# A change to a kernel

A Trainium2 kernel in raw Bass. Each change is traced through the code before it is run; then its result is given, and at the end why.

## The inputs

From the reference program:

~~~python
D_MODEL = 1024
BATCH = 1
SEQ = 128
DEPTH = 1
DEC_BATCH = 1
DEC_SEQ = 512
PAST_LEN = 128
GRID_W = 64
HEAD_DIM = 64
NA_HEADS = D_MODEL // (2 * HEAD_DIM)
DIFF_HEADS = D_MODEL // (4 * HEAD_DIM)
NA_WIDTH = NA_HEADS * HEAD_DIM
DIFF_WIDTH = DIFF_HEADS * 2 * HEAD_DIM
MIX_WIDTH = NA_WIDTH + DIFF_WIDTH
QKV_WIDTH = 3 * NA_WIDTH + 3 * DIFF_WIDTH
NA_WIN_H = 8
NA_WIN_W = 16
N_EXPERTS = 16
EC_CAPACITY_FACTOR = 2
D_FF = int(math.ceil(8 * D_MODEL / 3 / 128)) * 128
ROPE_THETA = 10000.0
Q_BLOCK = 128
NORM_EPS = 1e-5
NEG_INF = -1e30
DEEPNORM_ALPHA = (2.0 * DEPTH) ** 0.25
DEEPNORM_BETA = (8.0 * DEPTH) ** -0.25
kernel_name = "hybrid_na_diffattn_ec_moe_dit_step"
~~~

The reference program's inputs, by name, type and shape:

~~~text
x_prompt: float32 [1, 128, 1024]
x_sample: float32 [1, 512, 1024]
cache_na_k: float32 [1, 1, 8, 128, 64]
cache_na_v: float32 [1, 1, 8, 128, 64]
cache_diff_k: float32 [1, 1, 4, 2, 128, 64]
cache_diff_v: float32 [1, 1, 4, 128, 128]
c: float32 [1, 1024]
c_ctx: float32 [1024]
w_ada: float32 [1, 1024, 6144]
b_ada: float32 [1, 6144]
w_in: float32 [1, 1024, 3072]
w_out: float32 [1, 1024, 1024]
na_rel_bias: float32 [1, 8, 15, 31]
lambda_q1: float32 [1, 64]
lambda_k1: float32 [1, 64]
lambda_q2: float32 [1, 64]
lambda_k2: float32 [1, 64]
subln_g: float32 [1, 128]
ln1_g: float32 [1, 1024]
ln1_b: float32 [1, 1024]
ln2_g: float32 [1, 1024]
ln2_b: float32 [1, 1024]
w_router: float32 [1, 1024, 16]
w_gate: float32 [1, 16, 1024, 2816]
w_up: float32 [1, 16, 1024, 2816]
w_down: float32 [1, 16, 2816, 1024]
~~~

## The kernel

This version passes the check below. Parts that the changes do not touch are left out, as marked.

~~~python
import math
from contextlib import ExitStack
import numpy as np
import concourse.bass as bass
# ... lines 5 to 10 stand in the diff
D = 1024
KT = D // P
CTX = 128
LAT = 512
TOK = CTX + LAT
TT = TOK // P
GRID = 64
ROWS = LAT // GRID
HD = 64
GROUPS = 4
WIN_H, WIN_W = 8, 16
DR = 2 * WIN_H - 1
DC = 2 * WIN_W - 1
BX = DR + 1
E = 16
# ... lines 26 to 38 stand in the diff
PER_PAIR = 2 * 3 * NC_F
EXPERT_CHUNKS = E * 3 * NC_F
PAIRS = E // 2
ALPHA = 2.0 ** 0.25
# ... lines 43 to 45 left out
NEG = -1e30
PRIMED = 1
class Tally:
    def __init__(self, sem):
        self.sem, self.base, self.i, self.per, self.k = sem, 0, None, 0, 0
# ... lines 51 to 67 left out
def build(nc, a):
    ctx = ExitStack()
    with ctx:
# ... lines 71 to 87 stand in the diff
        iota1 = take(CAP_L)
        subg = take(P)
        lam_s = take(8)
        cosT = take(LAT)
# ... lines 92 to 99 left out
        rms = take(3 * 20).rearrange("p (c n) -> p c n", c=3)
        xT = take(KT * TOK).rearrange("p (k t) -> p k t", k=KT)
# ... lines 102 to 158 stand in the diff
        tokens_landed = sem("tokens_landed")
        landed = [sem(f"chunk_landed{i}") for i in range(RING)]
        chunk_used = sem("chunk_used")
# ... lines 162 to 166 left out
        def issue(eng, n):
            if n >= RING:
                eng.wait_ge(chunk_used, n - RING + 1)
            src = chunk_source(n) if n < FIRST_EXPERT_CHUNK else a["w_exp"][n - FIRST_EXPERT_CHUNK]
            eng.dma_start(ring[:, n % RING, :], src).then_inc(landed[n % RING], 16)
        def arrived(eng, n):
            eng.wait_ge(landed[n % RING], 16 * (n // RING + 1))
        def chain(ins):
            ins.then_inc(dve_own.sem, 1)
            dve_own.k += 1
            nc.vector.wait_ge(dve_own.sem, dve_own.value())
        def layer_norm(eng, x, var_sem, std_sem, t):
            for c in range(2):
                chain(eng.bn_stats(bnst[:, c, :], x[:, c * 512:(c + 1) * 512]))
            chain(eng.bn_aggr(bnag[:, 0:2], bnst))
            eng.tensor_scalar(bnag[:, 1:2], bnag[:, 1:2], EPS, None, ALU.add).then_inc(var_sem, 1)
            eng.wait_ge(std_sem, t + 1)
            chain(eng.reciprocal(bnag[:, 3:4], bnag[:, 2:3]))
            chain(eng.tensor_scalar(x, x, bnag[:, 0:1], bnag[:, 3:4], ALU.subtract, ALU.mult))
# ... lines 186 to 190 left out
        o_done = sem("o_done")
        k_stored = sem("k_stored")
# ... lines 193 to 198 stand in the diff
        tab_copied = sem("tab_copied")
        tab_stored = sem("tab_stored")
# ... lines 201 to 203 left out
        gates_stored = sem("gates_stored")
        h_done = sem("h_done")
        CK = 4
# ... lines 207 to 210 left out
        with nc.Block() as block:
            @block.sync
            def _(eng):
                for primed in (v_ready, negmax_ready, o_ready, p_ready, pt_copied, o_done, k_stored, v_stored,
                               scat_ready, scat_added):
                    eng.sem_inc(primed, PRIMED)
                for dst, name in CONSTS:
                    eng.dma_start(dst, a[name]).then_inc(const_landed, 16)
                eng.dma_start(colhot[0:DC], a["colhot"]).then_inc(const_landed, 16)
                eng.wait_ge(rpb_zero, 1)
                eng.dma_start(rpbT[0:DC, 0:2 * GROUPS * DR], a["rpbT"].rearrange("c h r -> c (h r)")).then_inc(const_landed, 16)
                eng.dma_start(lam_in, a["lambdas"].partition_broadcast(P)).then_inc(const_landed, 16)
                eng.dma_start(subg, a["subln_g"].partition_broadcast(P)).then_inc(const_landed, 16)
                for n in range(RING):
                    issue(eng, n)
                eng.dma_start(xT, a["xT"]).then_inc(tokens_landed, 16)
                for n in range(RING, ADA_CHUNKS + RING):
                    issue(eng, n)
            @block.gpsimd
            def _(eng):
                eng.memset(rpbT, 0.0).then_inc(rpb_zero, 1)
                eng.wait_ge(tab_copied, 2 * GRID // CK)
                for g in range(GROUPS):
                    eng.dma_start(bias_scratch[g], tables[:, 2 * g:2 * g + 2].rearrange("p h x c -> p (h x c)")
# ... lines 235 to 245 stand in the diff
                eng.wait_ge(const_landed, 16 * n_const)
                eng.wait_ge(wide_zero, 1)
                eng.activation(silu_w[:, :, 0:2], silu_c, ACT.Silu).then_inc(silu_done, 1)
                eng.wait_ge(mod_done, 1)
                eng.wait_ge(tokens_landed, 16)
                for k in range(0, KT, 2):
                    for v, t0, t1 in ((0, 0, CTX), (1, CTX, TOK)):
                        eng.activation(xT[:, k, t0:t1], xT[:, k, t0:t1], ACT.Identity,
                                       bias=modT[:, 0, k, v:v + 1], scale=modT[:, 1, k, v:v + 1]
                                       ).then_inc(h_done, 1)
            @block.tensor
            def _(eng):
# ... lines 258 to 268 left out
                for n in range(ADA_CHUNKS):
                    arrived(eng, n)
                    if n >= 4:
                        eng.wait_ge(ada_added, n - 3)
# ... lines 273 to 279 stand in the diff
            def _(eng):
                eng.wait_ge(const_landed, 16 * n_const)
                eng.memset(silu_w.rearrange("p k v -> p (k v)"), 0.0).then_inc(wide_zero, 1)
                chain(eng.memset(tables.rearrange("p h x c -> p (h x c)"), 0.0))
                for b in range(GRID // CK):
                    eng.wait_ge(tab_ready, b + 1)
                    for half in range(2):
                        p0 = 64 * half
                        src = ps[p0:p0 + 64, b % 4, :].rearrange("p (c n) -> p c n", c=CK)[:, :, 0:2 * GROUPS * DR]
                        dst = tables[p0:p0 + 64, :, half:half + DR, b * CK:(b + 1) * CK]
                        m = mask[p0:p0 + 64, b * CK:(b + 1) * CK].unsqueeze(1).unsqueeze(1)
                        eng.tensor_tensor(dst, src.rearrange("p c (h r) -> p h r c", r=DR),
                                          m.broadcast_to([64, 2 * GROUPS, DR, CK]), ALU.add).then_inc(tab_copied, 1)
                for m in range(2):
                    chain(eng.tensor_tensor_reduce(lam_tmp, lam_in[:, 2 * m, :], lam_in[:, 2 * m + 1, :], 1.0, 0.0,
                                                   ALU.mult, ALU.add, lam_s[:, m:m + 1]))
# ... lines 296 to 302 stand in the diff
                eng.wait_ge(ada_added, ADA_CHUNKS)
                for m in (1, 4):
                    ins = eng.tensor_scalar(modT[:, m], modT[:, m], 1.0, None, ALU.add)
# ... lines 306 to 310 left out
                for k in range(1, KT, 2):
# ... lines 312 to 317 stand in the diff
        bias_landed = sem("bias_landed")
# ... lines 319 to 331 left out
        with nc.Block() as block:
            @block.sync
            def _(eng):
# ... lines 335 to 398 left out
                    def turn(u):
                        kind, h, t, n, steps = U[u]
                        if kind == "na":
                            eng.wait_ge(p_ready, i * S_STEPS + steps[0] + 1 + PRIMED)
                        else:
                            eng.wait_ge(a_ready, i * TT + t + 1)
                        if u >= 1:
                            eng.wait_ge(pt_copied, i * NU + u + PRIMED)
                        for c in range(n // P):
                            mm = eng.transpose(ps[:, 4 + c // 4, (c % 4) * P:(c % 4 + 1) * P],
                                               Pb[:, steps[0] % 4, c * P:(c + 1) * P], ident)
                        mm.then_inc(pt_ready, 1)
# ... lines 411 to 468 left out
            def _(eng):
# ... lines 470 to 474 left out
                with eng.Fori(0, GROUPS) as i:
# ... lines 476 to 481 left out
                    for n, x in enumerate((qdf, kdf)):
# ... lines 483 to 488 left out
                        if n == 0:
                            for p0, x2 in ((0, qdfm[0]), (64, qdfm[1])):
                                eng.tensor_copy(x2[p0:p0 + 64, 0:CTX], x[p0:p0 + 64, 0:CTX])
                                ins = eng.tensor_tensor(x2[p0:p0 + 64, CTX:TOK], lat[p0:p0 + 64], tmp[p0:p0 + 64], ALU.add)
# ... lines 493 to 514 left out
                    def combine(u):
                        kind, h, t, n, steps = U[u]
                        s0, s1 = steps[0], steps[-1]
# ... lines 518 to 526 left out
                    def outputs(u):
                        kind, h, t, n, steps = U[u]
                        eng.wait_ge(o_ready, i * NU + u + 1 + PRIMED)
                        w = HD if kind == "na" else 2 * HD
                        off = 64 * h if kind == "na" else LAT
                        eng.tensor_scalar(O[:, t, bass.ds(i * P + off, w)], ps[:, 6 + u % 2, h * HD:h * HD + w], rec[:, u, 0:1],
                                          None, ALU.mult).then_inc(o_done, 1)
                    for k in range(NU + 2):
# ... lines 535 to 537 left out
                            combine(k - 1)
# ... lines 539 to 544 stand in the diff
        o_scaled = sem("o_scaled")
# ... lines 546 to 558 left out
        afft_ready = sem("afft_ready")
# ... lines 560 to 573 stand in the diff
                    issue(eng, n)
                eng.wait_ge(x1_done, TT)
                eng.dma_start(lnG, a["ln2_g"].partition_broadcast(P)).then_inc(route_landed, 16)
                eng.dma_start(lnB, a["ln2_b"].partition_broadcast(P)).then_inc(route_landed, 16)
            @block.tensor
            def _(eng):
# ... lines 580 to 613 left out
                for t in range(TT):
                    mm = eng.transpose(ps[0:E, t // 4, (t % 4) * P:(t % 4 + 1) * P], aff[:, t, :], ident)
                mm.then_inc(afft_ready, 1)
                eng.wait_ge(rank_done, 1)
# ... lines 618 to 627 stand in the diff
                eng.activation(rms[:, 1, :], rms[:, 0, :], ACT.Sqrt).then_inc(rms_rt, 1)
                for t in range(TT):
# ... lines 630 to 632 left out
                    eng.activation(OT.rearrange("p k t -> p (k t)"), ps[:, 0:2, :].rearrange("p b n -> p (b n)"),
                                   ACT.Copy).then_inc(ot_copied, 1)
                    eng.wait_ge(var_ready, t + 1)
                    eng.activation(bnag[:, 2:3], bnag[:, 1:2], ACT.Sqrt).then_inc(std_ready, 1)
                for t in range(TT):
# ... lines 638 to 641 left out
                    for k in range(KT):
                        ins = eng.activation(h2T[:, k, :], ps[:, 4 + k // 4, (k % 4) * P:(k % 4 + 1) * P], ACT.Identity,
                                             bias=modT[:, 3, k, v:v + 1], scale=modT[:, 4, k, v:v + 1])
# ... lines 645 to 652 stand in the diff
                for t in range(TT):
                    for h in range(GROUPS):
                        part = O[:, t, LAT + h * P:LAT + (h + 1) * P]
                        ins = eng.tensor_tensor_reduce(scr[:, 0:P], part, part, 1.0 / P, EPS, ALU.mult, ALU.add,
# ... lines 657 to 665 left out
                for t in range(TT):
                    for h in range(GROUPS):
                        part = O[:, t, LAT + h * P:LAT + (h + 1) * P]
                        ins = eng.scalar_tensor_tensor(out=part, in0=part, scalar=rms[:, 2, n:n + 1], in1=subg,
# ... lines 670 to 673 left out
                for t in range(TT):
# ... lines 675 to 682 left out
                    ins = eng.scalar_tensor_tensor(out=x1[:, t, :], in0=x1[:, t, :], scalar=ALPHA, in1=scr,
# ... lines 684 to 711 left out
                eng.tensor_tensor(rank[0:E], work[0:E], picked[0:E], ALU.mult).then_inc(rank_done, 1)
                eng.wait_ge(pos_ready, 1)
                chain(eng.tensor_copy(pos, ps[:, 2, 0:TT * E].rearrange("p (t e) -> p t e", t=TT)))
# ... lines 715 to 740 stand in the diff
                with eng.Fori(0, rounds) as r:
                    for m in range(RING):
                        n = first + m
                        eng.wait_ge(chunk_used, r * RING + (n - RING + 1))
                        eng.dma_start(ring[:, n % RING, :], a["w_exp"][r * RING + (n - FIRST_EXPERT_CHUNK)]
# ... lines 746 to 913 stand in the diff
    j = np.arange(P)
    rot = np.zeros((P, P), np.float32)
# ... lines 916 to 921 left out
    half = HD // 2
# ... lines 923 to 929 left out
    c0 = np.clip(w - WIN_W // 2, 0, GRID - WIN_W)
    inside = (w[None, :] >= c0[:, None]) & (w[None, :] < c0[:, None] + WIN_W)
    mask = np.where(inside, 0.0, NEG).astype(np.float32)
    x = np.arange(P)
    hot = (x[None, :] == (GRID + WIN_W - 1) - np.arange(DC)[:, None]).astype(np.float32)
    return {
# ... lines 936 to 940 left out
        "iota1": np.tile(np.arange(1, CAP_L + 1, dtype=np.float32), (P, 1)),
        "colhot": hot,
    }
def kernel(**inputs):
# ... lines 945 to 947 left out
    def rows_to_chunks(w, cols):
        return w.reshape(KT, P, -1, cols).transpose(2, 1, 0, 3)
    tokens = np.concatenate([x["x_prompt"][0], x["x_sample"][0]], axis=0)
# ... lines 951 to 961 stand in the diff
    v_df = x["cache_diff_v"][0, 0]
# ... lines 963 to 998 left out
~~~

## The check

Each version is built for the chip and then run in the instruction-level simulator with its race detector on. The run must end, and the outputs must be finite and agree with the reference within bounds. A version can fail by a data race, a semaphore race, a deadlock, NaN or inf, wrong values, a read of memory that it has not written, or a refusal by the build. The simulator fills memory that was never written with NaN and refuses most reads of bytes that still belong to an earlier tile.

## Change 1, to the kernel above

~~~diff
--- before.py
+++ after.py
@@ -5,6 +5,7 @@
 from concourse import mybir
 from concourse.alu_op_type import AluOpType as ALU
 F32 = mybir.dt.float32
+F32R = mybir.dt.float32r
 ACT = mybir.ActivationFunctionType
 AX_X = mybir.AxisListType.X
 P = 128
@@ -26,13 +27,14 @@
 CAP_L = 2 * LAT // E
 CAP_C = 2 * CTX // E
 CAP = CAP_L + CAP_C
-CAPW = 96
+STREAM = 96
+SPLIT_PRIMED = 2
 FF = 2816
 FT = FF // P
 CW = 2048
 FPC = 2
 NC_F = FT // FPC
-RING = 11
+RING = 6
 ADA_CHUNKS = 24
 OUT_CHUNKS = 4
 FIRST_EXPERT_CHUNK = ADA_CHUNKS + OUT_CHUNKS
@@ -71,17 +73,14 @@
         def sem(name):
             return ctx.enter_context(nc.semaphore(name))
         ring = ctx.enter_context(nc.sbuf_tensor("ring", [P, RING, CW], F32))
-        ARENA = 30600
-        arena = ctx.enter_context(nc.sbuf_tensor("arena", [P, ARENA], F32))
         ps = ctx.enter_context(nc.psum_tensor("ps", [P, 8, 512], F32))
         bias_scratch = nc.dram_tensor("bias_scratch", [GROUPS, P, 2 * BX * GRID], F32, kind="Internal").ap()
-        gate_scratch = nc.dram_tensor("gate_scratch", [2, KT, P], F32, kind="Internal").ap()
-        top = [0]
-        def take(n):
-            at = top[0]
-            top[0] += n
-            assert top[0] <= ARENA, top[0]
-            return arena[:, at:at + n]
+        gate_scratch = nc.dram_tensor("gate_scratch", [2, 2, KT, P], F32, kind="Internal").ap()
+        places = [ctx]
+        count = [0]
+        def take(n, dtype=F32):
+            count[0] += 1
+            return places[-1].enter_context(nc.sbuf_tensor(f"place{count[0]}", [P, n], dtype))[:, :]
         ident = take(P)
         modT = take(6 * KT * 2).rearrange("p (m k v) -> p m k v", m=6, k=KT)
         wroute = take(KT * E).rearrange("p (k e) -> p k e", k=KT)
@@ -102,57 +101,6 @@
         x1 = xT.rearrange("p k t -> p (k t)").rearrange("p (t d) -> p t d", t=TT)
         O = take(TT * D).rearrange("p (t d) -> p t d", t=TT)
         facc = O
-        rest = top[0]
-        win = take(3 * CW).rearrange("p (s k n) -> p s k n", s=3, k=KT)
-        bias = take(2 * BX * GRID).rearrange("p (h x c) -> p h x c", h=2, x=BX)
-        qna = [take(TOK) for _ in range(2)]
-        kna = take(TOK + CTX)
-        qdfm = [take(TOK) for _ in range(2)]
-        kdf = take(TOK + CTX)
-        V = take((TT + 1) * 256).rearrange("p (t n) -> p t n", t=TT + 1)
-        Pb = take(4 * 640).rearrange("p (b n) -> p b n", b=4)
-        PT = take(2 * 640).rearrange("p (b n) -> p b n", b=2)
-        qdf = PT[:, 0, :]
-        kout = take(256)
-        top[0] = rest
-        tables = take(2 * GROUPS * BX * GRID).rearrange("p (h x c) -> p h x c", h=2 * GROUPS, x=BX)
-        mask = take(GRID)
-        colhot = take(P)
-        rpbT = take(P)
-        lam_in = take(4 * HD).rearrange("p (m d) -> p m d", m=4)
-        lam_tmp = take(HD)
-        silu_w = take(KT * CAPW).rearrange("p (k v) -> p k v", k=KT)
-        top[0] = rest
-        selL = take(4 * E * CAP_L).rearrange("p (t e s) -> p t e s", t=4, e=E)
-        selC = take(E * CAP_C).rearrange("p (e s) -> p e s", e=E)
-        aff = take(TT * E).rearrange("p (t e) -> p t e", t=TT)
-        selGC = take(E * CAP_C)
-        GTc = take(2 * P).rearrange("p (a t) -> p a t", a=2)
-        lnG = take(D)
-        lnB = take(D)
-        rest2 = top[0]
-        G1 = take(2 * D).rearrange("p (v d) -> p v d", v=2)
-        OT = take(D).rearrange("p (k t) -> p k t", k=KT)
-        h2T = take(D).rearrange("p (k t) -> p k t", k=KT)
-        amax = take(TT)
-        asum = take(TT)
-        affT = take(TOK)
-        work = take(TOK)
-        picked = take(TOK)
-        rank = take(TOK)
-        zeros = take(TOK)
-        top8 = take(8)
-        pos = take(TT * E).rearrange("p (t e) -> p t e", t=TT)
-        scr = take(D)
-        top[0] = rest2
-        selG = take(4 * 2 * CAP_L).rearrange("p (t e s) -> p t e s", t=4, e=2)
-        GT = take(LAT)
-        XT = take(KT * 2 * CAPW).rearrange("p (k e s) -> p k e s", k=KT, e=2)
-        H = take(2 * FT * CAPW).rearrange("p (e f s) -> p e f s", e=2, f=FT)
-        YT = take(KT * P).rearrange("p (k s) -> p k s", k=KT)
-        YcT = take(KT * E * CAP_C).rearrange("p (k s) -> p k s", k=KT)
-        Y = take(D)
-        sg = take(2 * FPC * CAPW).rearrange("p (b f s) -> p b f s", b=2, f=FPC)
         def weights(slot):
             return ring[:, slot, :].rearrange("p (k n) -> p k n", k=KT)
         const_landed = sem("const_landed")
@@ -193,6 +141,14 @@
         v_stored = sem("v_stored")
         scat_ready = sem("scat_ready")
         scat_added = sem("scat_added")
+        places.append(ctx.enter_context(ExitStack()))
+        tables = take(2 * GROUPS * BX * GRID).rearrange("p (h x c) -> p h x c", h=2 * GROUPS, x=BX)
+        mask = take(GRID)
+        colhot = take(P)
+        rpbT = take(P)
+        lam_in = take(4 * HD).rearrange("p (m d) -> p m d", m=4)
+        lam_tmp = take(HD)
+        silu_w = take(KT * STREAM).rearrange("p (k v) -> p k v", k=KT)
         silu_done = sem("silu_done")
         mod_done = sem("mod_done")
         tab_ready = sem("tab_ready")
@@ -235,11 +191,12 @@
                                   ).then_inc(tab_stored, 16)
                 eng.wait_ge(mod_done, 1)
                 with nc.allow_non_contiguous_dma(reason="8 KiB turned from columns into rows"):
-                    for v in range(2):
-                        for k in range(KT):
-                            eng.dma_start(gate_scratch[v, k].unsqueeze(1), modT[:, 2, k, v:v + 1]
-                                          ).then_inc(gates_stored, 16)
-                eng.wait_ge(gates_stored, 16 * 2 * KT)
+                    for n, m in enumerate((2, 5)):
+                        for v in range(2):
+                            for k in range(KT):
+                                eng.dma_start(gate_scratch[n, v, k].unsqueeze(1), modT[:, m, k, v:v + 1]
+                                              ).then_inc(gates_stored, 16)
+                eng.wait_ge(gates_stored, 16 * 4 * KT)
                 eng.wait_ge(tab_stored, 16 * GROUPS)
             @block.scalar
             def _(eng):
@@ -273,7 +230,7 @@
                     w = weights(n % RING)
                     for j in range(2):
                         for k in range(KT):
-                            mm = eng.matmul(ps[:, 4 + n % 4, j * CAPW:(j + 1) * CAPW], w[:, k, j * P:(j + 1) * P],
+                            mm = eng.matmul(ps[:, 4 + n % 4, j * STREAM:(j + 1) * STREAM], w[:, k, j * P:(j + 1) * P],
                                             silu_w[:, k, :], start=(k == 0), stop=(k == KT - 1))
                     mm.then_inc(chunk_used, 1)
             @block.vector
@@ -296,7 +253,7 @@
                 flat, b_flat = modT.rearrange("p m k v -> p (m k) v"), badaT.rearrange("p m k -> p (m k)")
                 for n in range(ADA_CHUNKS):
                     eng.wait_ge(chunk_used, n + 1)
-                    src = ps[:, 4 + n % 4, 0:2 * CAPW].rearrange("p (j c) -> p j c", j=2)[:, :, 0:2]
+                    src = ps[:, 4 + n % 4, 0:2 * STREAM].rearrange("p (j c) -> p j c", j=2)[:, :, 0:2]
                     eng.tensor_tensor(flat[:, 2 * n:2 * n + 2, :], src,
                                       b_flat[:, 2 * n:2 * n + 2].unsqueeze(2).broadcast_to([P, 2, 2]), ALU.add
                                       ).then_inc(ada_added, 1)
@@ -312,6 +269,19 @@
                     for v, t0, t1 in ((0, 0, CTX), (1, CTX, TOK)):
                         eng.tensor_scalar(xT[:, k, t0:t1], xT[:, k, t0:t1], modT[:, 1, k, v:v + 1],
                                           modT[:, 0, k, v:v + 1], ALU.mult, ALU.add).then_inc(h_done, 1)
+        places.pop().close()
+        places.append(ctx.enter_context(ExitStack()))
+        win = take(3 * CW).rearrange("p (s k n) -> p s k n", s=3, k=KT)
+        bias = take(2 * BX * GRID).rearrange("p (h x c) -> p h x c", h=2, x=BX)
+        qna = [take(TOK) for _ in range(2)]
+        kna = take(TOK + CTX)
+        qdfm = [take(TOK) for _ in range(2)]
+        kdf = take(TOK + CTX)
+        V = take((TT + 1) * 256).rearrange("p (t n) -> p t n", t=TT + 1)
+        Pb = take(4 * 640).rearrange("p (b n) -> p b n", b=4)
+        PT = take(2 * 640).rearrange("p (b n) -> p b n", b=2)
+        qdf = PT[:, 0, :]
+        kout = take(256)
         U, S_STEPS = units()
         NU = len(U)
         win_landed = [sem(f"win_landed{i}") for i in range(3)]
@@ -539,6 +509,26 @@
                         if k >= 2:
                             outputs(k - 2)
                 dve_own.leave(GROUPS)
+        places.pop().close()
+        selL = take(4 * E * CAP_L).rearrange("p (t e s) -> p t e s", t=4, e=E)
+        selC = take(E * CAP_C).rearrange("p (e s) -> p e s", e=E)
+        aff = take(TT * E).rearrange("p (t e) -> p t e", t=TT)
+        lnG = take(D)
+        lnB = take(D)
+        places.append(ctx.enter_context(ExitStack()))
+        G1 = take(2 * D).rearrange("p (v d) -> p v d", v=2)
+        OT = take(D).rearrange("p (k t) -> p k t", k=KT)
+        h2T = take(D).rearrange("p (k t) -> p k t", k=KT)
+        amax = take(TT)
+        asum = take(TT)
+        affT = take(TOK)
+        work = take(TOK)
+        picked = take(TOK)
+        rank = take(TOK)
+        zeros = take(TOK)
+        top8 = take(8)
+        pos = take(TT * E).rearrange("p (t e) -> p t e", t=TT)
+        scr = take(D)
         route_landed = sem("route_landed")
         rms_sq = sem("rms_sq")
         rms_rt = sem("rms_rt")
@@ -560,14 +550,12 @@
         rank_done = sem("rank_done")
         pos_ready = sem("pos_ready")
         sel_done = sem("sel_done")
-        gtc_ready = sem("gtc_ready")
-        gtc_copied = sem("gtc_copied")
         NT = TT * GROUPS
         with nc.Block() as block:
             @block.sync
             def _(eng):
                 eng.dma_start(x1, a["x"].rearrange("t p d -> p t d")).then_inc(route_landed, 16)
-                eng.dma_start(G1, gate_scratch.rearrange("v k p -> v (k p)").partition_broadcast(P)).then_inc(route_landed, 16)
+                eng.dma_start(G1, gate_scratch[0].rearrange("v k p -> v (k p)").partition_broadcast(P)).then_inc(route_landed, 16)
                 eng.dma_start(lnG, a["ln1_g"].partition_broadcast(P)).then_inc(route_landed, 16)
                 eng.dma_start(lnB, a["ln1_b"].partition_broadcast(P)).then_inc(route_landed, 16)
                 for n in range(ADA_CHUNKS + RING, ADA_CHUNKS + RING + OUT_CHUNKS):
@@ -618,10 +606,6 @@
                 for t in range(TT):
                     mm = eng.transpose(ps[:, 2, t * E:(t + 1) * E], rank[0:E, t * P:(t + 1) * P], ident[0:E, 0:E])
                 mm.then_inc(pos_ready, 1)
-                eng.wait_ge(sel_done, 1)
-                for c in range(2):
-                    mm = eng.transpose(ps[:, 3, c * P:(c + 1) * P], selGC[:, c * P:(c + 1) * P], ident)
-                mm.then_inc(gtc_ready, 1)
             @block.scalar
             def _(eng):
                 eng.wait_ge(rms_sq, 1)
@@ -645,8 +629,6 @@
                     ins.then_inc(h2_done, 1)
                 eng.wait_ge(logit_sub, 1)
                 eng.activation(aff, aff, ACT.Exp).then_inc(aff_exp, 1)
-                eng.wait_ge(gtc_ready, 1)
-                eng.activation(GTc.rearrange("p a t -> p (a t)"), ps[:, 3, 0:256], ACT.Copy).then_inc(gtc_copied, 1)
             @block.vector
             def _(eng):
                 n = 0
@@ -715,26 +697,46 @@
                 for t in range(1, TT):
                     eng.tensor_tensor(selL[:, t - 1], pos[:, t, :].unsqueeze(2).broadcast_to([P, E, CAP_L]),
                                       iota1.unsqueeze(1).broadcast_to([P, E, CAP_L]), ALU.is_equal)
-                chain(eng.tensor_tensor(selC, pos[:, 0, :].unsqueeze(2).broadcast_to([P, E, CAP_C]),
-                                        iota1[:, 0:CAP_C].unsqueeze(1).broadcast_to([P, E, CAP_C]), ALU.is_equal))
-                eng.tensor_tensor(selGC.rearrange("p (e s) -> p e s", e=E), selC,
-                                  aff[:, 0, :].unsqueeze(2).broadcast_to([P, E, CAP_C]), ALU.mult
+                eng.tensor_tensor(selC, pos[:, 0, :].unsqueeze(2).broadcast_to([P, E, CAP_C]),
+                                  iota1[:, 0:CAP_C].unsqueeze(1).broadcast_to([P, E, CAP_C]), ALU.is_equal
                                   ).then_inc(sel_done, 1)
+        places.pop().close()
+        selG = take(TT * CAP).rearrange("p (t s) -> p t s", t=TT)
+        GT = take(TOK)
+        X = take(2 * KT * CAP).rearrange("p (e k s) -> p e k s", e=2, k=KT)
+        hid = take(2 * 256).rearrange("p (b n) -> p b n", b=2)
+        sg = take(2 * 256).rearrange("p (b n) -> p b n", b=2)
+        Y = take(D)
+        wH, wL = (take(2 * CW, F32R).rearrange("p (b n) -> p b n", b=2) for _ in range(2))
+        xH, xL = (take(2 * KT * CAP, F32R).rearrange("p (e k s) -> p e k s", e=2, k=KT) for _ in range(2))
+        hH, hL = (take(FT * CAP, F32R).rearrange("p (f s) -> p f s", f=FT) for _ in range(2))
         gather_ready = sem("gather_ready")
-        gather_done = sem("gather_done")
+        x_done = sem("x_done")
+        xh_done = sem("xh_done")
+        xsplit_done = sem("xsplit_done")
         selg_done = sem("selg_done")
         gt_ready = sem("gt_ready")
         gt_copied = sem("gt_copied")
+        wh_done = sem("wh_done")
+        piece_used = sem("piece_used")
         silu_ready = sem("silu_ready")
         h_ready = sem("h_ready")
-        yt_done = sem("yt_done")
-        y_ready = sem("y_ready")
+        ht_ready = sem("ht_ready")
+        hh_done = sem("hh_done")
+        hsplit_done = sem("hsplit_done")
         y_copied = sem("y_copied")
         acc_zero = sem("acc_zero")
-        C2 = 2 * NC_F
+        PIECES = 3 * NC_F
+        S10 = 2 * TT
+        G_BANKS = (6, 7, 3)
+        def split_count(j, m):
+            return j * PER_PAIR + (FIRST_EXPERT_CHUNK + m + 1)
+        def used_count(j, m):
+            return j * PER_PAIR + (m + 1 + SPLIT_PRIMED)
         with nc.Block() as block:
             @block.sync
             def _(eng):
+                eng.sem_inc(piece_used, SPLIT_PRIMED)
                 first = ADA_CHUNKS + OUT_CHUNKS + RING
                 rounds = (FIRST_EXPERT_CHUNK + EXPERT_CHUNKS - first) // RING
                 assert first + rounds * RING == FIRST_EXPERT_CHUNK + EXPERT_CHUNKS
@@ -746,168 +748,190 @@
                                       ).then_inc(landed[n % RING], 16)
             @block.tensor
             def _(eng):
-                eng.wait_ge(gtc_copied, 1)
+                def three(out, xh, xl, wh, wl, start, stop):
+                    eng.matmul(out, xh, wh, start=start, stop=False)
+                    eng.matmul(out, xh, wl, start=False, stop=False)
+                    return eng.matmul(out, xl, wh, start=False, stop=stop)
                 with eng.Fori(0, PAIRS) as j:
+                    eng.wait_ge(scat_added, j * 2 * S10 + PRIMED)
                     for k in range(KT):
-                        bank, c0 = k // 3, (k % 3) * 2 * CAP
+                        bank, c0 = G_BANKS[k // 3], (k % 3) * 2 * CAP
                         for t in range(1, TT):
                             eng.matmul(ps[:, bank, c0:c0 + 2 * CAP_L], x1[:, t, k * P:(k + 1) * P],
                                        selL[:, t - 1, bass.ds(j * 2, 2), :], start=(t == 1), stop=(t == TT - 1))
                         mm = eng.matmul(ps[:, bank, c0 + 2 * CAP_L:c0 + 2 * CAP], x1[:, 0, k * P:(k + 1) * P],
                                         selC[:, bass.ds(j * 2, 2), :], start=True, stop=True)
                     mm.then_inc(gather_ready, 1)
-                    eng.wait_ge(selg_done, j + 1)
-                    for t in range(4):
-                        mm = eng.transpose(ps[:, 3, t * P:(t + 1) * P], selG[:, t].rearrange("p e s -> p (e s)"), ident)
-                    mm.then_inc(gt_ready, 1)
-                    eng.wait_ge(gather_done, j * 2 * KT + 2 * KT)
+                    eng.wait_ge(x_done, j * 2 * KT + 2 * KT)
+                    eng.wait_ge(xsplit_done, j + 1)
+                    def turn(e, q):
+                        eng.wait_ge(h_ready, j * 2 * NC_F + e * NC_F + q + 1)
+                        if (e, q) >= (0, 2):
+                            eng.wait_ge(hsplit_done, j * 2 * NC_F + e * NC_F + q - 1)
+                        for f in range(FPC):
+                            c0 = (q % 2) * 256 + f * P
+                            mm = eng.transpose(ps[:, 2, c0:c0 + CAP], hid[0:CAP, q % 2, f * P:(f + 1) * P],
+                                               ident[0:CAP, 0:CAP])
+                        mm.then_inc(ht_ready, 1)
                     for e in range(2):
-                        for c in range(NC_F):
-                            q = e * NC_F + c
-                            if q >= 2:
-                                eng.wait_ge(h_ready, j * C2 + q - 1)
-                            for w in range(2):
-                                m = e * 3 * NC_F + 2 * c + w
-                                n = FIRST_EXPERT_CHUNK + m
-                                eng.wait_ge(landed[n % RING], j * (16 * PER_PAIR // RING) + 16 * (n // RING + 1))
+                        eng.wait_ge(selg_done, j * 2 + e + 1)
+                        if e == 1:
+                            eng.wait_ge(hsplit_done, j * 2 * NC_F + NC_F)
+                        for t in range(TT):
+                            out = ps[0:CAP, 2, 0:P] if t == 0 else ps[0:CAP, 3, (t - 1) * P:t * P]
+                            mm = eng.transpose(out, selG[:, t, :], ident)
+                        mm.then_inc(gt_ready, 1)
+                        eng.wait_ge(gt_copied, j * 2 + e + 1)
+                        for p in range(PIECES):
+                            m = e * PIECES + p
+                            b = m % 2
+                            if p < 2 * NC_F:
+                                q, half = p // 2, p % 2
+                                if half == 0 and (e, q) >= (0, 2):
+                                    eng.wait_ge(h_ready, j * 2 * NC_F + e * NC_F + q - 1)
+                                eng.wait_ge(chunk_used, split_count(j, m))
+                                for k in range(KT // 2):
+                                    kk = half * (KT // 2) + k
+                                    mm = three(ps[0:CAP, q % 2, :], xH[:, e, kk, :], xL[:, e, kk, :],
+                                               wH[:, b, k * 512:(k + 1) * 512], wL[:, b, k * 512:(k + 1) * 512],
+                                               kk == 0, kk == KT - 1)
+                            else:
+                                c = p - 2 * NC_F
+                                eng.wait_ge(hsplit_done, j * 2 * NC_F + e * NC_F + c + 1)
+                                if e == 1 and c == 0:
+                                    eng.wait_ge(y_copied, j * 2 + 1)
+                                eng.wait_ge(chunk_used, split_count(j, m))
                                 for f in range(FPC):
-                                    c0 = (w * FPC + f) * CAPW
-                                    for k in range(KT):
-                                        mm = eng.matmul(ps[:, q % 2, c0:c0 + CAPW],
-                                                        weights(n % RING)[:, k, f * P:(f + 1) * P], XT[:, k, e, :],
-                                                        start=(k == 0), stop=(k == KT - 1))
-                                mm.then_inc(chunk_used, 1)
+                                    for d in range(2):
+                                        w0 = f * D + d * 512
+                                        mm = three(ps[0:CAP, 4 + d, :], hH[:, c * FPC + f, :], hL[:, c * FPC + f, :],
+                                                   wH[:, b, w0:w0 + 512], wL[:, b, w0:w0 + 512],
+                                                   c == 0 and f == 0, c == NC_F - 1 and f == FPC - 1)
+                            mm.then_inc(piece_used, 1)
+                            if p % 2 == 1 and 3 <= p <= 2 * NC_F + 1:
+                                turn(e, (p - 3) // 2)
+                        eng.wait_ge(y_copied, j * 2 + e + 1)
+                        for s in range(S10):
+                            if e or s >= 2:
+                                eng.wait_ge(scat_added, j * 2 * S10 + e * S10 + s - 1 + PRIMED)
+                            eng.matmul(ps[:, 6 + s % 2, :], GT[0:CAP, (s // 2) * P:(s // 2 + 1) * P],
+                                       Y[0:CAP, (s % 2) * 512:(s % 2 + 1) * 512], start=True, stop=True
+                                       ).then_inc(scat_ready, 1)
+            @block.scalar
+            def _(eng):
+                with eng.Fori(0, PAIRS) as j:
+                    eng.wait_ge(x_done, j * 2 * KT + 2 * KT)
+                    flat = "p e k s -> p (e k s)"
+                    eng.activation(xH.rearrange(flat), X.rearrange(flat), ACT.Copy).then_inc(xh_done, 1)
+                    for e in range(2):
+                        for p in range(PIECES):
+                            m = e * PIECES + p
+                            n = FIRST_EXPERT_CHUNK + m
+                            eng.wait_ge(landed[n % RING], j * (16 * PER_PAIR // RING) + 16 * (n // RING + 1))
+                            eng.wait_ge(piece_used, used_count(j, m - 2))
+                            eng.activation(wH[:, m % 2, :], ring[:, n % RING, :], ACT.Copy).then_inc(wh_done, 1)
+                            if p == 1:
+                                eng.wait_ge(gt_ready, j * 2 + e + 1)
+                                eng.activation(GT[0:CAP, 0:P], ps[0:CAP, 2, 0:P], ACT.Copy)
+                                eng.activation(GT[0:CAP, P:TOK], ps[0:CAP, 3, :], ACT.Copy).then_inc(gt_copied, 1)
+                            if p % 2 == 1 and 3 <= p <= 2 * NC_F + 1:
+                                q = (p - 3) // 2
+                                qq = e * NC_F + q
+                                eng.wait_ge(piece_used, used_count(j, m - 2))
+                                if qq >= 2:
+                                    eng.wait_ge(h_ready, j * 2 * NC_F + qq - 1)
+                                eng.activation(sg[0:CAP, q % 2, :], ps[0:CAP, q % 2, 0:256], ACT.Silu
+                                               ).then_inc(silu_ready, 1)
+                            if p % 2 == 1 and 5 <= p <= 2 * NC_F + 3:
+                                q = (p - 5) // 2
+                                eng.wait_ge(ht_ready, j * 2 * NC_F + e * NC_F + q + 1)
+                                src = ps[:, 2, (q % 2) * 256:(q % 2 + 1) * 256].rearrange("p (f s) -> p f s", f=FPC)
+                                eng.activation(hH[:, q * FPC:(q + 1) * FPC, :], src[:, :, 0:CAP], ACT.Copy
+                                               ).then_inc(hh_done, 1)
+                        eng.wait_ge(piece_used, used_count(j, (e + 1) * PIECES - 1))
+                        eng.activation(Y[0:CAP], ps[0:CAP, 4:6, :].rearrange("p b n -> p (b n)"), ACT.Copy
+                                       ).then_inc(y_copied, 1)
+            @block.vector
+            def _(eng):
+                eng.memset(facc.rearrange("p t d -> p (t d)"), 0.0).then_inc(acc_zero, 1)
+                eng.memset(selG.rearrange("p t s -> p (t s)"), 0.0).then_inc(acc_zero, 1)
+                eng.wait_ge(acc_zero, 2)
+                with eng.Fori(0, PAIRS) as j:
+                    def scatter_matrix(e):
                         if e == 1:
-                            eng.wait_ge(yt_done, j * 8 + 4)
-                        for c in range(NC_F):
-                            q = e * NC_F + c
-                            m = e * 3 * NC_F + 2 * NC_F + c
-                            n = FIRST_EXPERT_CHUNK + m
-                            eng.wait_ge(h_ready, j * C2 + q + 1)
-                            eng.wait_ge(landed[n % RING], j * (16 * PER_PAIR // RING) + 16 * (n // RING + 1))
-                            wd = ring[:, n % RING, :].rearrange("p (f d) -> p f d", f=FPC)
-                            for f in range(FPC):
-                                ft = c * FPC + f
-                                for k in range(KT):
-                                    mm = eng.matmul(ps[:, 4 + k // 4, (k % 4) * CAPW:(k % 4 + 1) * CAPW],
-                                                    wd[:, f, k * P:(k + 1) * P], H[:, e, ft, :],
-                                                    start=(ft == 0 and k % 4 == 0), stop=(ft == FT - 1),
-                                                    skip_group_check=True)
-                            mm.then_inc(chunk_used, 1)
-                    eng.wait_ge(yt_done, j * 8 + 8)
-                    eng.wait_ge(scat_added, j * 8 + PRIMED)
-                    for k in range(KT):
-                        mm = eng.transpose(ps[:, 6 + k // 4, (k % 4) * P:(k % 4 + 1) * P], YT[:, k, :], ident)
-                    mm.then_inc(y_ready, 1)
-                    eng.wait_ge(y_copied, j + 1)
-                    eng.wait_ge(gt_copied, j + 1)
-                    for s in range(8):
-                        if s >= 2:
-                            eng.wait_ge(scat_added, j * 8 + s - 1 + PRIMED)
-                        eng.matmul(ps[:, 6 + s % 2, :], GT[:, (s // 2) * P:(s // 2 + 1) * P],
-                                   Y[:, (s % 2) * 512:(s % 2 + 1) * 512], start=True, stop=True
-                                   ).then_inc(scat_ready, 1)
-            @block.scalar
-            def _(eng):
-                with eng.Fori(0, PAIRS) as j:
-                    eng.wait_ge(gt_ready, j + 1)
-                    eng.wait_ge(scat_ready, j * 8 + PRIMED)
-                    eng.activation(GT, ps[:, 3, :], ACT.Copy).then_inc(gt_copied, 1)
-                    for q in range(C2):
-                        e, c = q // NC_F, q % NC_F
-                        eng.wait_ge(chunk_used, j * PER_PAIR + ADA_CHUNKS + OUT_CHUNKS + e * 3 * NC_F + 2 * c + 2)
-                        if q >= 2:
-                            eng.wait_ge(h_ready, j * C2 + q - 1)
-                        eng.activation(sg[:, q % 2].rearrange("p f s -> p (f s)"), ps[:, q % 2, 0:FPC * CAPW], ACT.Silu
-                                       ).then_inc(silu_ready, 1)
-                    eng.wait_ge(y_ready, j + 1)
-                    eng.activation(Y, ps[:, 6:8, :].rearrange("p b n -> p (b n)"), ACT.Copy).then_inc(y_copied, 1)
-            @block.vector
-            def _(eng):
-                chain(eng.memset(XT.rearrange("p k e s -> p (k e s)"), 0.0))
-                eng.memset(facc.rearrange("p t d -> p (t d)"), 0.0).then_inc(acc_zero, 1)
-                eng.wait_ge(acc_zero, 1)
-                with eng.Fori(0, PAIRS) as j:
-                    eng.tensor_tensor(selG, selL[:, :, bass.ds(j * 2, 2), :],
-                                      aff[:, 1:TT, bass.ds(j * 2, 2)].unsqueeze(3).broadcast_to([P, 4, 2, CAP_L]),
-                                      ALU.mult).then_inc(selg_done, 1)
+                            eng.wait_ge(gt_ready, j * 2 + 1)
+                        ea = j * 2 + e
+                        eng.tensor_tensor(selG[:, 0, CAP_L:CAP].unsqueeze(1), selC[:, bass.ds(ea, 1), :],
+                                          aff[:, 0, bass.ds(ea, 1)].unsqueeze(2).broadcast_to([P, 1, CAP_C]), ALU.mult)
+                        eng.tensor_tensor(selG[:, 1:TT, 0:CAP_L].unsqueeze(2), selL[:, :, bass.ds(ea, 1), :],
+                                          aff[:, 1:TT, bass.ds(ea, 1)].unsqueeze(3).broadcast_to([P, 4, 1, CAP_L]),
+                                          ALU.mult).then_inc(selg_done, 1)
+                    scatter_matrix(0)
                     eng.wait_ge(gather_ready, j + 1)
                     for k in range(KT):
-                        bank, c0 = k // 3, (k % 3) * 2 * CAP
+                        bank, c0 = G_BANKS[k // 3], (k % 3) * 2 * CAP
                         for v, b0, n, s0 in ((1, c0, CAP_L, 0), (0, c0 + 2 * CAP_L, CAP_C, CAP_L)):
                             src = ps[:, bank, b0:b0 + 2 * n].rearrange("p (e s) -> p e s", e=2)
-                            eng.tensor_scalar(XT[:, k, :, s0:s0 + n], src, modT[:, 4, k, v:v + 1],
-                                              modT[:, 3, k, v:v + 1], ALU.mult, ALU.add).then_inc(gather_done, 1)
+                            eng.tensor_scalar(X[:, :, k, s0:s0 + n], src, modT[:, 4, k, v:v + 1],
+                                              modT[:, 3, k, v:v + 1], ALU.mult, ALU.add).then_inc(x_done, 1)
+                    eng.wait_ge(xh_done, j + 1)
+                    eng.tensor_tensor(xL, X, xH.bitcast(F32), ALU.subtract).then_inc(xsplit_done, 1)
                     for e in range(2):
-                        for c in range(NC_F):
-                            q = e * NC_F + c
-                            eng.wait_ge(silu_ready, j * C2 + q + 1)
-                            eng.tensor_tensor(H[:, e, c * FPC:(c + 1) * FPC, :], sg[:, q % 2],
-                                              ps[:, q % 2, FPC * CAPW:2 * FPC * CAPW].rearrange("p (f s) -> p f s", f=FPC),
-                                              ALU.mult).then_inc(h_ready, 1)
-                        eng.wait_ge(chunk_used, j * PER_PAIR + ADA_CHUNKS + OUT_CHUNKS + (e + 1) * 3 * NC_F)
-                        for b in range(2):
-                            src = ps[:, 4 + b, 0:4 * CAPW].rearrange("p (k s) -> p k s", k=4)
-                            g = modT[:, 5, 4 * b:4 * b + 4, :]
-                            eng.tensor_tensor(YT[:, 4 * b:4 * b + 4, e * CAP_L:(e + 1) * CAP_L], src[:, :, 0:CAP_L],
-                                              g[:, :, 1:2].broadcast_to([P, 4, CAP_L]), ALU.mult).then_inc(yt_done, 1)
-                            eng.tensor_tensor(YcT[:, 4 * b:4 * b + 4, bass.ds(j * 2 * CAP_C + e * CAP_C, CAP_C)],
-                                              src[:, :, CAP_L:CAP], g[:, :, 0:1].broadcast_to([P, 4, CAP_C]),
-                                              ALU.mult).then_inc(yt_done, 1)
-                    for s in range(8):
-                        eng.wait_ge(scat_ready, j * 8 + s + 1 + PRIMED)
-                        dst = facc[:, 1 + s // 2, (s % 2) * 512:(s % 2 + 1) * 512]
-                        eng.tensor_tensor(dst, ps[:, 6 + s % 2, :], dst, ALU.add).then_inc(scat_added, 1)
-        yc_ready = sem("yc_ready")
-        yc_copied = sem("yc_copied")
-        cscat_ready = sem("cscat_ready")
-        cacc_done = sem("cacc_done")
+                        for p in range(PIECES):
+                            m = e * PIECES + p
+                            n = FIRST_EXPERT_CHUNK + m
+                            eng.wait_ge(wh_done, j * PER_PAIR + m + 1)
+                            eng.tensor_tensor(wL[:, m % 2, :], ring[:, n % RING, :], wH[:, m % 2, :].bitcast(F32),
+                                              ALU.subtract).then_inc(chunk_used, 1)
+                            if e == 0 and p == 4:
+                                scatter_matrix(1)
+                            if p % 2 == 1 and 3 <= p <= 2 * NC_F + 1:
+                                q = (p - 3) // 2
+                                eng.wait_ge(silu_ready, j * 2 * NC_F + e * NC_F + q + 1)
+                                if (e, q) >= (0, 2):
+                                    eng.wait_ge(ht_ready, j * 2 * NC_F + e * NC_F + q - 1)
+                                eng.tensor_tensor(hid[0:CAP, q % 2, :], sg[0:CAP, q % 2, :],
+                                                  ps[0:CAP, q % 2, 256:512], ALU.mult).then_inc(h_ready, 1)
+                            if p % 2 == 1 and 5 <= p <= 2 * NC_F + 3:
+                                q = (p - 5) // 2
+                                eng.wait_ge(hh_done, j * 2 * NC_F + e * NC_F + q + 1)
+                                src = ps[:, 2, (q % 2) * 256:(q % 2 + 1) * 256].rearrange("p (f s) -> p f s", f=FPC)
+                                eng.tensor_tensor(hL[:, q * FPC:(q + 1) * FPC, :], src[:, :, 0:CAP],
+                                                  hH[:, q * FPC:(q + 1) * FPC, :].bitcast(F32), ALU.subtract
+                                                  ).then_inc(hsplit_done, 1)
+                        for s in range(S10):
+                            eng.wait_ge(scat_ready, j * 2 * S10 + e * S10 + s + 1 + PRIMED)
+                            dst = facc[:, s // 2, (s % 2) * 512:(s % 2 + 1) * 512]
+                            eng.tensor_tensor(dst, ps[:, 6 + s % 2, :], dst, ALU.add).then_inc(scat_added, 1)
         var2_ready = sem("var2_ready")
         std2_ready = sem("std2_ready")
         y_done = sem("y_done")
         stored = sem("stored")
+        g2_landed = sem("g2_landed")
+        G2 = selL.rearrange("p t e s -> p (t e s)")[:, 0:2 * D].rearrange("p (v d) -> p v d", v=2)
         with nc.Block() as block:
             @block.sync
             def _(eng):
-                for n, t in enumerate((1, 2, 3, 4, 0)):
-                    eng.wait_ge(y_done, n + 1)
+                eng.dma_start(G2, gate_scratch[1].rearrange("v k p -> v (k p)").partition_broadcast(P)
+                              ).then_inc(g2_landed, 16)
+                for t in range(TT):
+                    eng.wait_ge(y_done, t + 1)
                     eng.dma_start(a["y"][t], x1[:, t, :]).then_inc(stored, 16)
                 eng.wait_ge(stored, 16 * TT)
-            @block.tensor
-            def _(eng):
-                for c in range(2):
-                    if c:
-                        eng.wait_ge(yc_copied, 1)
-                    for k in range(KT):
-                        mm = eng.transpose(ps[:, k // 4, (k % 4) * P:(k % 4 + 1) * P], YcT[:, k, c * P:(c + 1) * P], ident)
-                    mm.then_inc(yc_ready, 1)
-                    eng.wait_ge(yc_copied, c + 1)
-                    for s in range(2):
-                        mm = eng.matmul(ps[:, 2 + s, :], GTc[:, c, :], Y[:, s * 512:(s + 1) * 512],
-                                        start=(c == 0), stop=(c == 1))
-                    mm.then_inc(cscat_ready, 1)
             @block.scalar
             def _(eng):
-                for c in range(2):
-                    eng.wait_ge(yc_ready, c + 1)
-                    if c:
-                        eng.wait_ge(cscat_ready, 1)
-                    eng.activation(Y, ps[:, 0:2, :].rearrange("p b n -> p (b n)"), ACT.Copy).then_inc(yc_copied, 1)
                 for t in range(TT):
                     eng.wait_ge(var2_ready, t + 1)
                     eng.activation(bnag[:, 2:3], bnag[:, 1:2], ACT.Sqrt).then_inc(std2_ready, 1)
             @block.vector
             def _(eng):
                 eng.wait_ge(route_landed, 16 * 6)
-                for n, t in enumerate((1, 2, 3, 4, 0)):
-                    x = x1[:, t, :]
-                    if t == 0:
-                        eng.wait_ge(cscat_ready, 2)
-                        mix = ps[:, 2:4, :].rearrange("p b n -> p (b n)")
-                    else:
-                        mix = facc[:, t, :]
-                    chain(eng.scalar_tensor_tensor(out=x, in0=x, scalar=ALPHA, in1=mix, op0=ALU.mult, op1=ALU.add))
-                    layer_norm(eng, x, var2_ready, std2_ready, n)
+                eng.wait_ge(g2_landed, 16)
+                for t in range(TT):
+                    x, f = x1[:, t, :], facc[:, t, :]
+                    chain(eng.tensor_tensor(f, f, G2[:, min(t, 1), :], ALU.mult))
+                    chain(eng.scalar_tensor_tensor(out=x, in0=x, scalar=ALPHA, in1=f, op0=ALU.mult, op1=ALU.add))
+                    layer_norm(eng, x, var2_ready, std2_ready, t)
                     chain(eng.tensor_tensor(x, x, lnG, ALU.mult))
                     eng.tensor_tensor(x, x, lnB, ALU.add).then_inc(y_done, 1)
 def constants():
@@ -951,11 +975,11 @@
     w_in = x["w_in"][0].reshape(KT, P, 6, GROUPS, P)
     w_in = np.stack([w_in[:, :, [0, 1]], w_in[:, :, [3, 4]], w_in[:, :, [2, 5]]], axis=0)
     w_in = w_in.transpose(4, 0, 2, 1, 3, 5).reshape(GROUPS, 3, P, KT, 256)
-    gate = x["w_gate"][0].reshape(E, KT, P, NC_F, 256).transpose(0, 3, 2, 1, 4).reshape(E, NC_F, 1, P, CW)
-    up = x["w_up"][0].reshape(E, KT, P, NC_F, 256).transpose(0, 3, 2, 1, 4).reshape(E, NC_F, 1, P, CW)
+    gate_up = np.stack([x["w_gate"][0].reshape(E, 2, KT // 2, P, NC_F, 256),
+                        x["w_up"][0].reshape(E, 2, KT // 2, P, NC_F, 256)], axis=0)
+    gate_up = gate_up.transpose(1, 5, 2, 4, 3, 0, 6).reshape(E, 2 * NC_F, P, CW)
     down = x["w_down"][0].reshape(E, NC_F, FPC, P, D).transpose(0, 1, 3, 2, 4).reshape(E, NC_F, P, CW)
-    gu = np.concatenate([gate, up], axis=2).reshape(E, 2 * NC_F, P, CW)
-    w_exp = np.concatenate([gu, down], axis=1).reshape(EXPERT_CHUNKS, P, CW)
+    w_exp = np.concatenate([gate_up, down], axis=1).reshape(EXPERT_CHUNKS, P, CW)
     k_na = x["cache_na_k"][0, 0].reshape(GROUPS, 2, CTX, HD).transpose(0, 1, 3, 2).reshape(GROUPS, P, CTX)
     k_df = x["cache_diff_k"][0, 0].transpose(0, 1, 3, 2).reshape(GROUPS, P, CTX)
     v_na = x["cache_na_v"][0, 0].reshape(GROUPS, 2, CTX, HD).transpose(0, 2, 1, 3).reshape(GROUPS, CTX, P)
~~~

### Trace

1. Hunks in order.
 - F32R added. CAPW becomes STREAM=96, SPLIT_PRIMED=2, RING 11 to 6.
 - The arena becomes scoped sbuf tensors. gate_scratch gains a leading 2, so m=5 is stored too; gates_stored target is 16·4·8=512.
 - GTc, selGC, gtc_* and YcT go. G1 reads gate_scratch[0].
 - Expert block: PE makes [80, 512] outputs from F32R splits. ACT makes wH, xH, hH; DVE makes wL, xL, hL. PSUM: 0/1 gate-up, 2 hidden transposes and GT t=0, 3 GT and gather, 4/5 down, 6/7 gather and scatter.
 - chunk_used moves to DVE; piece_used is new. The last block applies G2, aliased on selL. The host reorders gate/up.

2. Ring numbers. CAP=80, NC_F=11, PER_PAIR=66. first=24+4+6=34, rounds=(28+528-34)/6=87, and 34+522=556, so the assert holds. 66/6=11 fills per slot per pair gives 176, equal to `16 * PER_PAIR // RING`. Block 1 issues to chunk 29 (wait 24); block 3 issues 30 to 33 (waits 25 to 28), all met by the 28 early chunks. Loop chunk 34 waits for 29, the split of expert piece 0.

3. Space. The old ring and arena were 22528+30600 words. Old expert allocation past `rest` was 18256 words, so the persistent part is at most 12344. New expert phase: ring 12288, persistent 12344, selL/selC/aff/lnG/lnB 6480, then 400+640+1280+512+512+1024+8192+2560+3520=18640. The sum is 49752 words, 199008 bytes, below about 208 KiB. Attention needs 12288+12344+17920. It fits. Freed scopes are reused only after a Block ends.

4. Host layout. Stack axes (gu, E, half, k, P, NC_F, 256), transposed by (1,5,2,4,3,0,6), give E, c, half, P, k, gu, 256. Per k that is 512 columns, gate then up, matching `k * 512` and the later 0:256 Silu and 256:512 multiply.

5. Do wH/wL and piece_used line up? ACT waits `used_count(j, m - 2)`=66j+m+1. At m=0 it is 1, met by the primed 2; PE's first increment comes only after wh_done and chunk_used, hence after that wait. m=2 needs 3, piece 0 done; m=65 of pair 0 needs 66, piece 63 done. chunk_used for piece m is 66j+29+m, raised by DVE after both ACT and DVE have read the slot. No second increment can meet these waits early.

6. Scatter matrix. selG is zeroed and acc_zero≥2 waited. t=0 fills columns 64:80, t≥1 columns 0:64. Shapes [P,1,16] and [P,4,1,64] agree. The e=1 rewrite waits `gt_ready, j * 2 + 1`. GT rows 0:80 are fully written before use, and `gt_copied` releases banks 2 and 3.

7. Gather banks 6, 7, 3: three k times 160 columns is 480. The pair starts with scat_added≥20j+1, all earlier adds. X receives 0:64 and 64:80 for every k, and xL waits for xh_done, which itself follows x_done.

8. Expert boundary: q=10 and the next q=0 both use buffer 0, yet ACT waits only h_ready≥22j+10 at e=1, q=0. Is the eleventh product ordered? ACT first made the Y copy, which waits for piece 32; PE's piece 32 waited for hsplit_done≥22j+11, after h_ready of q=10. Ordered indirectly. The same chain covers banks 0/1, hid, sg and hH.

9. Deadlock check. Turn(10) follows piece 23, whose c=1 needs only hsplit 2. hH(10) sits at p=25 and needs piece 23. Piece 32 needs hsplit 11, already available. Scatter s=0 at e=1 waits 20j+10, that is nine adds, all free to finish; s=9 waits 20j+19. Progress everywhere.

10. Bank 2, by bank rather than by byte. PE's turn(q) writes `ps[:, 2, c0:c0 + CAP]`, c0=(q%2)·256+128f. ACT reads the half of q for hH, DVE reads it for hL. Turn(q) waits for h_ready of q and `hsplit_done, j * 2 * NC_F + e * NC_F + q - 1`. Take q=1, e=0, j=0: h_ready≥2 alone; no hsplit wait exists. h_ready 2 is raised by DVE's hid(1) at p=5, and DVE's hL(0) comes after it. So PE may transpose into columns 256:512 of bank 2 while DVE reads columns 0:256 for hL(0), and while ACT reads them for hH(0).

11. Could another wait close it? Before turn(1) PE runs piece 5, waiting for chunk_used≥34, raised by wL(5), which precedes hid(1) and hL(0) on DVE. ACT's hH(0) follows silu(1); PE awaits silu(1) only through h_ready, not hH(0). Middle trip q=5: hsplit_done≥4 means hL(3) finished; hL(4) and hH(4) remain open. Last, q=10: hsplit_done≥9, hL(9) open. Nothing orders them.

12. A second pair in that bank: ACT's hH(1) at p=7 needs ht_ready≥2, silu(2) and piece 5. DVE's hL(0) stands after wL(5), but none of those waits includes it; wL(6) gates piece 6. ACT and DVE may both read bank 2. The Trainium skill's "PSUM — Partial Sum Buffer" says two engines in one bank and quadrant at once collide even on disjoint columns, reads against reads included, and asks for a guard by bank × quadrant. Both engines read all 128 partitions, so quadrants do not separate them. The bytes are disjoint, so a byte-only view would see nothing; typical timing may also keep the turn late, since PE still has piece 5 to run.

13. Operands. F32R pairs stay F32R on both matmul sides; transposes use F32 with ident[0:80, 0:80]. VectorE reads at most one PSUM tensor per instruction. Hidden slices [P,2,80] match. Down sums start once per bank 4 and 5.

14. Final block. route_landed 96 is six loads; G2 needs 2048 of selL's 4096 words, after the block end, with its own semaphore. The gate per token commutes with the sum over experts, and gate_scratch[1] is written in block 1. Removed gtc waits have no leftover waiter.

15. Weighing. Values, counts, space and progress close. The open place is bank 2, shared in halves by PE, ACT and DVE with waits that guard halves, first met in pair 0 between turn(1) and hH(0)/hL(0). The forecast is a PSUM bank conflict reported as a data race, with doubt over whether the check flags disjoint columns.

Verdict before the run: it fails with a data race (chance of passing: 46 in 100).

### Result

The version failed with a data race.

~~~text
PsumBankConflict: PSUM bank conflict (core 0): PE WRITE(ps) and the earlier DVE READ(ps) both use PSUM bank 2, partitions 0-31, and nothing orders them: the earlier instruction is DVE instruction #672 and engine PE is only synchronized with DVE instructions through #671.
Prior Instruction I-4936 : DVE TensorTensor wait:S[hh_done]>=R[DVE_tmp_4892] out=[dt.float32r@place67_set:[[1760, 128], [1, 160]]] in=[dt.float32@ps_set+1024:[[4096, 128], [128, 2], [1, 80]], dt.float32@place66_set:[[1760, 128], [1, 160]]] op=AluOpType.subtract  update:S[hsplit_done]++1
Current Instruction I-3118 :  PE Matmult wait:S[h_ready]>=R[PE_tmp_3115] out=[dt.float32@ps_set+1280:[[4096, 128], [1, 80]]] in=[dt.float32@place1_set:[[128, 80], [1, 80]], dt.float32@place59_set+256:[[512, 80], [1, 128]]] start_tensor_calc=True stop_tensor_calc=True is_transpose=True tile_size=(128, 128) tile_position=(0, 0) 
~~~

## Trying a fix

Steps 10 to 12 found it. PE's write at `ps` +1280 is turn(1), `hid` at place59+256; DVE #672's read at +1024 is hL(0). Both use bank 2. `turn` must wait for every earlier hL, which also puts hH(q) behind hL(q-1).

~~~diff
--- before.py
+++ after.py
@@ -767,6 +767,6 @@
                     def turn(e, q):
                         eng.wait_ge(h_ready, j * 2 * NC_F + e * NC_F + q + 1)
-                        if (e, q) >= (0, 2):
-                            eng.wait_ge(hsplit_done, j * 2 * NC_F + e * NC_F + q - 1)
+                        if (e, q) >= (0, 1):
+                            eng.wait_ge(hsplit_done, j * 2 * NC_F + e * NC_F + q)
                         for f in range(FPC):
                             c0 = (q % 2) * 256 + f * P
~~~

Turn(q) now follows hL(q-1), itself after hH(q-1); `ht_ready` then holds hH(q) behind both, so every pair in bank 2 is ordered. hL(q-1) stands at p=2q+3, needs only turn(q-1) and pieces PE has passed, so no cycle appears. The wait meets exact counts and no space changes. The remaining risk is a later fault that the early stop hid, in the loop's bounds, the splits or the final block. Chance of passing: 84 in 100.

The patched version passed the check.

The run confirms that the raised wait clears the reported conflict and that the loop still ends with values within bounds; the patched version was not run on a chip. The patch cures the fault: each turn now waits for the reads of the turn before it. It gives up the overlap of turn(q) with hH(q-1) and hL(q-1). Bank 3 is free from each `gt_copied` to the next `selG` transposes or the next gather, and could have taken the odd turns instead.

## Why change 1 failed

Between two engines, a PSUM bank within a quadrant of 32 partitions is the unit that a wait has to guard. The skill page on PSUM measures TensorE writes against VectorE reads in one bank and quadrant, disjoint columns included, as `PSUM_COLLISION` with mostly wrong read data. A chip run would be harmed whenever the two overlap; not run. Before the change no hidden transposes existed: the double buffer `ps[:, q % 2, ...]` gave each gate-up result a whole bank.

The trace in hindsight. The forecast was right. Step 10 decided it by treating bank 2 as one unit. Step 11 tried the remaining waits, and its values recount: `chunk_used` 34, hL(4) open at q=5, hL(9) open at q=10. One detail in step 13 is too broad: only the hidden transposes use `ident[0:CAP, 0:CAP]`, while the `selG` transposes take the whole `ident`, as their 128-partition input needs. It does not bear on the result. Step 2's claim that waits 25 to 28 are met rests partly on left-out lines, the out-projection's increments of `chunk_used`. The result settles the closing doubt: the check does flag disjoint columns of a bank. The second pair in step 12, ACT's hH(1) against DVE's hL(0), was not reported. In the patched version turn(1) waits for hL(0), and hH(1) waits for turn(1), so that pair is ordered too.

To carry over. When a PSUM double buffer is made of two halves of one bank, check that any two accesses to that bank by different engines in the same 32-partition quadrant are ordered, whichever half each one touches and reads against reads included.
